# A change to a kernel

A Trainium2 kernel in Tile for eight cores. Each change is traced through the code before it is run; then its result is given, and at the end why.

## The inputs

From the reference program:

~~~python
D_MODEL = 1024
BATCH = 1
SEQ = 4096
DEPTH = 1
MEM_LEN = 256
EPS = 1e-6
LRU_WIDTH = D_MODEL
LRU_HEADS = 8
LRU_HEAD_DIM = LRU_WIDTH // LRU_HEADS
CONV_WIDTH = 4
LRU_C = 8.0
GLA_HEADS = 4
GLA_DV = D_MODEL // 8
GLA_DK = GLA_DV // 2
GLA_V_WIDTH = GLA_HEADS * GLA_DV
GLA_K_WIDTH = GLA_HEADS * GLA_DK
GLA_RANK = 16
GLA_TAU = 16.0
GLA_CHUNK = 64
XA_HEADS = 4
XA_HEAD_DIM = D_MODEL // 8
XA_WIDTH = XA_HEADS * XA_HEAD_DIM
MIX_WIDTH = LRU_WIDTH + GLA_V_WIDTH + XA_WIDTH
IN_SIZES = (LRU_WIDTH, GLA_K_WIDTH, GLA_K_WIDTH, GLA_V_WIDTH, GLA_RANK, XA_WIDTH, MIX_WIDTH)
IN_WIDTH = LRU_WIDTH + 2 * GLA_K_WIDTH + GLA_V_WIDTH + GLA_RANK + XA_WIDTH + MIX_WIDTH
kernel_name = "hybrid_rglru_gla_memxattn_parallel_heads"
_first_inputs = setup_float32
_narrow_inputs = setup_float32
~~~

The reference program's inputs, by name, type and shape, before any split over the cores:

~~~text
x: bfloat16 [1, 4096, 1024]
mem: bfloat16 [1, 256, 1024]
norm_g: bfloat16 [1, 1024]
mem_norm_g: bfloat16 [1, 1024]
w_in: bfloat16 [1, 1024, 4624]
conv_w: bfloat16 [1, 4, 1024]
conv_b: bfloat16 [1, 1024]
lru_w_a: bfloat16 [1, 8, 128, 128]
lru_b_a: bfloat16 [1, 8, 128]
lru_w_i: bfloat16 [1, 8, 128, 128]
lru_b_i: bfloat16 [1, 8, 128]
lru_lambda: bfloat16 [1, 1024]
gla_w_g2: bfloat16 [1, 16, 256]
gla_b_g: bfloat16 [1, 256]
gla_norm_g: bfloat16 [1, 512]
w_mem_kv: bfloat16 [1, 1024, 1024]
w_out: bfloat16 [1, 2048, 1024]
final_norm_g: bfloat16 [1024]
~~~

## The kernel

This version passes the check below.

~~~python
import contextlib
import numpy as np
import concourse.bass as bass
from concourse import mybir
from concourse.libnrt import PhysicalAddress, get_dma_mask_from_physical, logical_to_physical_core_id
ACT = mybir.ActivationFunctionType
ALU = mybir.AluOpType
AX = mybir.AxisListType
F32 = mybir.dt.float32
F32R = mybir.dt.float32r
BF16 = mybir.dt.bfloat16
F16 = mybir.dt.float16
U8 = mybir.dt.uint8
ALL = ("core_a", "core_b", "hbm")
GROUPS = [list(range(8))]
T = 512
NB = 4
EPS = 1e-6
def input_shard_spec():
    return {"x": (None, ALL, None), "w_mem_kv": (None, None, ALL)}
def _tables():
    import ml_dtypes
    ident = np.eye(128, dtype=np.float32)
    j = np.arange(128)[:, None]
    i = np.arange(128)[None, :]
    cm = np.tile((j <= i).astype(np.uint8)[:, None, :], (1, 4, 1)).reshape(128, 512)
    sm = np.ones((128, 512), np.float32)
    sm[:, ::128] = 0.0
    rk = np.zeros((8, 128, 88), np.float32)
    for p in range(8):
        rk[p, :, p] = 1.0
        if p > 0:
            rk[p, :, 8 + p - 1] = 1.0
        rk[p, :, 16:24] = (np.arange(8) < p)
        for r in range(8):
            for r2 in range(8):
                rk[p, :, 24 + r * 8 + r2] = 1.0 if r < r2 < p else 0.0
    return ident.astype(ml_dtypes.bfloat16), ident.astype(np.float16), cm, sm, rk
def kernel(tc, ins, outs):
    nc = tc.nc
    es = contextlib.ExitStack()
    with es:
        E = mybir.EngineType
        es.enter_context(tc.manual_schedule(engines={E.PE, E.Activation, E.DVE}))
        _body(tc, nc, es, ins, outs[0])
def _to_rank0(tc, cc, rec, src):
    for arm in tc.SwitchCoreId([mybir.EngineType.Pool], n=128):
        rank = arm.logical % 8
        group = [logical_to_physical_core_id(arm.logical - rank + r, arm.node_id_4, trn_type="TRN2") for r in range(8)]
        mask = get_dma_mask_from_physical(group[rank], group[0])
        pa = PhysicalAddress.from_phys(group[0])
        for n in range(2):
            cc.remote_dma(rec[:, rank, n * 512:(n + 1) * 512], src[:, n], remote_sem=cc.sems[n],
                          pid=pa.pnc, routing_id=pa.rid, dma_engine_mask=mask)
        if rank == 0:
            inc = sum(bin(get_dma_mask_from_physical(g, group[0])).count("1") for g in group)
            for n in range(2):
                cc.wait_inc(cc.sems[n], inc, acquire=[rec[:, :, n * 512:(n + 1) * 512]])
def _body(tc, nc, es, ins, out):
    ident_d, identh_d, cm_d, sm_d, rk_d = [nc.inline_tensor(a, name=f"tab{i}") for i, a in enumerate(_tables())]
    cst = es.enter_context(tc.sbuf_pool(name="cst", bufs=1))
    ps = es.enter_context(tc.psum_pool(name="ps", bufs=1))
    wpool = es.enter_context(tc.sbuf_pool(name="wp", bufs=5))
    wk = es.enter_context(tc.sbuf_pool(name="wk", bufs=2))
    lru_cm = tc.sbuf_pool(name="lru", bufs=1)
    lru = lru_cm.__enter__()
    early_cm = tc.sbuf_pool(name="early", bufs=1)
    early = early_cm.__enter__()
    def pt(shape, dt, tag, name):
        return ps.tile(shape, dt, tag=tag, bufs=4, name=name)
    xs = wpool.tile([128, NB, 1024], BF16, tag="w", name="xs")
    xv = ins["x"][0].rearrange("(b p) d -> p b d", p=128)
    for b in range(NB):
        nc.sync.dma_start(out=xs[:, b, :], in_=xv[:, b, :])
    eps_t = cst.tile([128, 1], F32, name="eps_t")
    nc.vector.memset(eps_t[:], EPS)
    warm = cst.tile([128, 1], F32, name="warm")
    nc.scalar.activation(warm[:], eps_t[:], ACT.Sqrt)
    ngr = cst.tile([8, 128], BF16, name="ngr")
    nc.scalar.dma_start(out=ngr[:], in_=ins["norm_g"][:].rearrange("o (k p) -> (o k) p", p=128))
    identh = cst.tile([128, 128], F16, name="identh")
    nc.scalar.dma_start(out=identh[:], in_=identh_d[:])
    ident = cst.tile([128, 128], BF16, name="ident")
    nc.scalar.dma_start(out=ident[:], in_=ident_d[:])
    win = ins["w_in"][0].rearrange("(k p) n -> p k n", p=128)
    def load_w(c0, n, parts=1):
        t = wpool.tile([128, 8, n], BF16, tag="w", name=f"w{c0}")
        s = n // parts
        for i in range(parts):
            nc.sync.dma_start(out=t[:, :, i * s:(i + 1) * s], in_=win[:, :, c0 + i * s:c0 + (i + 1) * s])
        return t
    wu = [load_w(0, 512, 2)]
    memx = wpool.tile([128, 2, 1024], BF16, tag="w", name="memx")
    nc.sync.dma_start(out=memx[:], in_=ins["mem"][0].rearrange("(b p) d -> p b d", p=128))
    wu.append(load_w(512, 512))
    wa = cst.tile([128, 8, 128], BF16, name="wa")
    wi = cst.tile([128, 8, 128], BF16, name="wi")
    nc.sync.dma_start(out=wa[:], in_=ins["lru_w_a"][0].rearrange("h i j -> i h j"))
    nc.sync.dma_start(out=wi[:], in_=ins["lru_w_i"][0].rearrange("h i j -> i h j"))
    wkv = cst.tile([128, 8, 128], BF16, name="wkv")
    nc.sync.dma_start(out=wkv[:], in_=ins["w_mem_kv"][0].rearrange("(k p) n -> p k n", p=128))
    wgl = cst.tile([128, 8, 16], BF16, name="wgl")
    prow = cst.tile([128, 128], BF16, name="prow")
    nc.gpsimd.memset(prow[:], 0.0)
    PO = {}
    r0 = 0
    def prm(name, ap, n):
        nonlocal r0
        nc.gpsimd.dma_start(out=prow[r0:r0 + n, :], in_=ap)
        PO[name] = r0
        r0 += n
    prm("mg", ins["mem_norm_g"][:].rearrange("o (k p) -> (o k) p", p=128), 8)
    prm("cb", ins["conv_b"][:].rearrange("o (k p) -> (o k) p", p=128), 8)
    prm("cw", ins["conv_w"][0].rearrange("w (k p) -> (w k) p", p=128), 32)
    prm("ba", ins["lru_b_a"][0], 8)
    prm("bi", ins["lru_b_i"][0], 8)
    prm("lam", ins["lru_lambda"][:].rearrange("o (k p) -> (o k) p", p=128), 8)
    prm("bg", ins["gla_b_g"][:].rearrange("o (k p) -> (o k) p", p=128), 2)
    prm("gn", ins["gla_norm_g"][:].rearrange("o (k p) -> (o k) p", p=128), 4)
    nc.gpsimd.dma_start(out=wgl[:], in_=win[:, :, 2048:2064])
    wg2 = cst.tile([16, 256], BF16, name="wg2")
    nc.gpsimd.dma_start(out=wg2[:], in_=ins["gla_w_g2"][0])
    kdz = cst.tile([128, 4, T], BF16, name="kdz")
    nc.gpsimd.memset(kdz[:], 0.0)
    att = cst.tile([128, 4, T], BF16, name="att")
    nc.gpsimd.memset(att[:], 0.0)
    sm = cst.tile([128, 512], F32, name="sm")
    nc.gpsimd.dma_start(out=sm[:], in_=sm_d[:])
    pid = nc.gpsimd.partition_id()
    rk = cst.tile([128, 88], F32, name="rk")
    nc.gpsimd.dma_start(out=rk[:], in_=rk_d[bass.ds(pid, 1), :, :].rearrange("o p f -> (o p) f"))
    cm = cst.tile([128, 512], U8, name="cm")
    nc.sync.dma_start(out=cm[:], in_=cm_d[:])
    wqk = load_w(1024, 512)
    wv = load_w(1536, 512)
    wgx = load_w(2064, 512)
    fng = cst.tile([128, 1024], BF16, name="fng")
    nc.sync.dma_start(out=fng[:], in_=ins["final_norm_g"][:].partition_broadcast(128))
    ones = cst.tile([128, 1], BF16, name="ones")
    nc.vector.memset(ones[:], 1.0)
    mhalf = cst.tile([128, 16], F32, name="mhalf")
    nc.vector.memset(mhalf[:], -0.5)
    sz = cst.tile([128, 4, 2, 128], BF16, name="sz")
    gam = cst.tile([128, 8], F32, name="gam")
    def rstd_of(ss, n):
        rs = wk.tile([128, 1], F32, tag="rs", bufs=4, name="rs")
        nc.scalar.activation(rs[:], ss, ACT.Sqrt, bias=eps_t[:], scale=1.0 / n)
        rr = wk.tile([128, 1], F32, tag="rr", bufs=8, name="rr")
        nc.vector.reciprocal(rr[:], rs[:])
        return rr
    def sumsq(src):
        junk = early.tile([128, 1024], BF16, tag="junk", bufs=1, name="junk")
        ss = wk.tile([128, 1], F32, tag="ss", bufs=4, name="ss")
        nc.scalar.activation(junk[:], src, ACT.Square, accum_out=ss[:])
        return rstd_of(ss[:], 1024)
    def scaled(src, rr):
        h = early.tile([128, 1024], F16, tag="h", bufs=2, name="h")
        nc.vector.tensor_scalar(h[:], src, rr[:], None, ALU.mult)
        return h
    def h_T(h):
        tp = pt([128, 8, 128], F16, "aux", "tp")
        for k in range(8):
            nc.tensor.transpose(tp[:, k, :], h[:, k * 128:(k + 1) * 128], identh[:])
        return tp
    def g_evac(tp, g, dst):
        g = g.unsqueeze(2).to_broadcast([128, 8, 128])
        nc.vector.tensor_tensor(dst, tp[:], g, ALU.mult)
    hT = cst.tile([128, 8, T], F16, name="hT")
    mT = early.tile([128, 8, 256], F16, name="mT")
    glr = cst.tile([16, T], BF16, name="glr")
    pu = [pt([128, T], F32, "mm", "pu") for _ in range(4)]
    def u_half(m, half):
        sl = slice(256 * half, 256 * half + 256)
        for k in range(8):
            nc.tensor.matmul(pu[m][:, sl], lhsT=wu[0][:, k, m * 128:(m + 1) * 128], rhs=hT[:, k, sl],
                             start=(k == 0), stop=(k == 7))
    par = cst.tile([128, 128], F32, name="par")
    srcs = [(xs[:, b, :], gam[:], hT[:, :, b * 128:(b + 1) * 128]) for b in range(NB)]
    srcs += [(memx[:, b, :], par[:, 0:8], mT[:, :, b * 128:(b + 1) * 128]) for b in range(2)]
    tps = {}
    wz = cst.tile([128, T], BF16, name="wz")
    nc.vector.memset(wz[:], 0.0)
    def warm_pe(n):
        for _ in range(n):
            nc.tensor.matmul(pu[3][:], lhsT=wz[:, 0:128], rhs=wz[:], start=True, stop=True)
    warm_pe(9)
    for b in range(NB):
        h = scaled(srcs[b][0], sumsq(srcs[b][0]))
        tps[b] = h_T(h)
        if b == 0:
            pn = pt([128, 8], F32, "aux", "pn")
            nc.tensor.matmul(pn[:], lhsT=ngr[:], rhs=identh[0:8, 0:8], start=True, stop=True)
        if b == 1:
            nc.vector.tensor_copy(gam[:], pn[:])
        if b > 0:
            g_evac(tps[b - 1], *srcs[b - 1][1:])
        if b < 3:
            warm_pe(1)
    for m in range(4):
        u_half(m, 0)
    g_evac(tps[3], *srcs[3][1:])
    pp = pt([128, 128], F32, "aux", "pp")
    nc.tensor.matmul(pp[:], lhsT=prow[:], rhs=identh[:], start=True, stop=True)
    nc.vector.tensor_copy(par[:], pp[:])
    hb = cst.tile([128, 16], F32, name="hb")
    nc.vector.tensor_scalar(hb[:], par[:, PO["ba"]:PO["ba"] + 16], 0.5, None, ALU.mult)
    nbg = cst.tile([128, 2], F32, name="nbg")
    nc.vector.tensor_scalar(nbg[:], par[:, PO["bg"]:PO["bg"] + 2], -1.0, None, ALU.mult)
    def col(name, k=0):
        return par[:, PO[name] + k:PO[name] + k + 1]
    def proj(w, off, n=128):
        p = pt([n, T], F32, "mm", "pmm")
        for k in range(8):
            nc.tensor.matmul(p[:], lhsT=w[:, k, off:off + n], rhs=hT[:, k, :], start=(k == 0), stop=(k == 7))
        return p
    uT = lru.tile([128, 8, 3 + T], BF16, name="uT")
    mlt = uT[:, :, 3:]
    uc = lru.tile([128, 8, T], BF16, tag="uc", name="uc")
    aa = lru.tile([128, 8, T], F32, name="aa")
    bx = lru.tile([128, 8, T], BF16, name="bx")
    sumr = cst.tile([128, 8], F32, name="sumr")
    hs = cst.tile([128, 24], BF16, name="hs")
    tcv = {}
    def uevac(m, p):
        nc.scalar.copy(uT[:, m, 3:], p[:])
        nc.gpsimd.tensor_copy(hs[:, 3 * m:3 * m + 3], uT[:, m, T:T + 3])
        w0 = PO["cw"] + m
        t = lru.tile([128, T], BF16, tag="tcv", bufs=3, name="tcv")
        nc.gpsimd.tensor_scalar(t[:, 3:], uT[:, m, 3:T], par[:, w0:w0 + 1], col("cb", m), ALU.mult, ALU.add)
        tcv[m] = t
    def conv(*ms):
        for kk in range(1, 4):
            for m in ms:
                w0 = PO["cw"] + m
                dst = uc[:, m, 3:] if kk == 3 else tcv[m][:, 3:]
                nc.vector.scalar_tensor_tensor(dst, uT[:, m, 3 + kk:kk + T], par[:, w0 + 8 * kk:w0 + 8 * kk + 1], tcv[m][:, 3:], ALU.mult, ALU.add)
    def gates(m):
        pr = pt([128, T], F32, "aux", "pr")
        nc.tensor.matmul(pr[:, 3:], lhsT=wa[:, m, :], rhs=uc[:, m, 3:], start=True, stop=True)
        pi = pt([128, T], F32, "aux", "pi")
        nc.tensor.matmul(pi[:, 3:], lhsT=wi[:, m, :], rhs=uc[:, m, 3:], start=True, stop=True)
        return pr, pi
    def tanhs(m, g):
        nc.scalar.activation(aa[:, m, 3:], g[0][:, 3:], ACT.Tanh, bias=hb[:, m:m + 1], scale=0.5, accum_out=sumr[:, m:m + 1])
        nc.scalar.activation(bx[:, m, 3:], g[1][:, 3:], ACT.Tanh, bias=hb[:, 8 + m:9 + m], scale=0.5)
    def bx0(m):
        nc.vector.scalar_tensor_tensor(bx[:, m, 3:], bx[:, m, 3:], 1.0, uc[:, m, 3:], ALU.add, ALU.mult)
    def exps(m):
        a2 = lru.tile([128, T], F32, tag="a2", bufs=2, name="a2")
        if m > 4:
            nc.scalar.activation(a2[:, 3:], aa[:, m, 3:], ACT.Exp, bias=cc2[:, m:m + 1], scale=cc2[:, m:m + 1])
        nc.scalar.activation(aa[:, m, 3:], aa[:, m, 3:], ACT.Exp, bias=cc1[:, m:m + 1], scale=cc1[:, m:m + 1])
        if m <= 4:
            nc.gpsimd.tensor_tensor(a2[:, 3:], aa[:, m, 3:], aa[:, m, 3:], ALU.mult)
        nc.gpsimd.tensor_scalar(mlt[:, m, 3:], a2[:, 3:], -0.25, 0.25, ALU.mult, ALU.add)
    spl = lru.tile([128, 2, T], F32, tag="spl", name="spl")
    for b in (4, 5):
        tps[b] = scaled(srcs[b][0], sumsq(srcs[b][0]))
    for m in range(4):
        u_half(m, 1)
        uevac(m, pu[m])
        if m == 1:
            conv(0, 1)
    for b in (4, 5):
        g_evac(h_T(tps[b]), *srcs[b][1:])
    conv(2, 3)
    pg = pt([16, T], F32, "aux", "pg")
    for k in range(8):
        nc.tensor.matmul(pg[:], lhsT=wgl[:, k, :], rhs=hT[:, k, :], start=(k == 0), stop=(k == 7))
    nc.scalar.copy(glr[:], pg[:])
    kvp = pt([128, 256], F32, "aux", "kvp")
    for k in range(8):
        nc.tensor.matmul(kvp[:], lhsT=wkv[:, k, :], rhs=mT[:, k, :], start=(k == 0), stop=(k == 7))
    kvs = cst.tile([128, 256], F32R, name="kvs")
    nc.scalar.copy(kvs[:], kvp[:])
    splam = cst.tile([128, 8], F32, name="splam")
    nc.scalar.activation(splam[:], par[:, PO["lam"]:PO["lam"] + 8], ACT.Softplus, scale=-1.0)
    cc1 = cst.tile([128, 8], F32, name="cc1")
    cc2 = cst.tile([128, 8], F32, name="cc2")
    nc.vector.tensor_scalar(cc2[:], splam[:], -8.0, None, ALU.mult)
    ccT = cst.tile([128, 8], F32, name="ccT")
    nc.vector.tensor_scalar(cc1[:], splam[:], -4.0, None, ALU.mult)
    nc.vector.tensor_scalar(ccT[:], splam[:], -4.0 * T, None, ALU.mult)
    for t in range(2):
        pl = pt([128, T], F32, "aux", "pl")
        nc.tensor.matmul(pl[:], lhsT=wg2[:, t * 128:(t + 1) * 128], rhs=glr[:], start=True, stop=True)
        nc.scalar.activation(spl[:, t, :], pl[:], ACT.Softplus, bias=nbg[:, t:t + 1], scale=-1.0)
    cum = cst.tile([128, 2, T], F32, name="cum")
    kva = cst.tile([128, 8, 256], F32R, name="kva")
    G = {}
    for m in range(4, 8):
        p = proj(wu[1], (m - 4) * 128)
        uevac(m, p)
        G[m - 4] = gates(m - 4)
        if m >= 5:
            tanhs(m - 5, G[m - 5])
        if m % 2:
            conv(m - 1, m)
    with tc.collective(replica_groups=GROUPS, shared_outs=[kva[:]], sems=1) as cc:
        inc = cc.remote_dma_broadcast_einops(kva[:], kvs[:], remote_sem=cc.sems[0], repeat="R p f -> S p R f")
        cc.wait_inc(cc.sems[0], inc, acquire=[kva[:]])
    hr = cst.tile([128, 8, 24], BF16, name="hr")
    with tc.collective(replica_groups=GROUPS, shared_outs=[hr[:]], sems=1) as cc:
        inc = cc.remote_dma_broadcast_einops(hr[:], hs[:], remote_sem=cc.sems[0], repeat="R p f -> S p R f")
        cc.wait_inc(cc.sems[0], inc, acquire=[hr[:]])
    for t in range(2):
        nc.vector.tensor_tensor_scan(cum[:, t, :], sm[:], spl[:, t, :], 0.0, ALU.mult, ALU.add)
    qs = lru.tile([128, 2, T], BF16, tag="qs", name="qs")
    ks = lru.tile([128, 2, T], BF16, tag="ks", name="ks")
    vs = cst.tile([128, 4, 512], BF16, name="vs")
    c4 = cum[:].rearrange("p t (c i) -> p t c i", i=128)
    dm = spl
    sdec = cst.tile([128, 3, 2, 4], F32, name="sdec")
    dml = wk.tile([128, 2, 4], F32, tag="dml", bufs=1, name="dml")
    eq = lru.tile([128, 2, T], BF16, tag="eq", name="eq")
    ek = lru.tile([128, 2, T], BF16, tag="ek", name="ek")
    ld = cst.tile([128, 2], F32, name="ld")
    qd = cst.tile([128, 2, T], BF16, name="qd")
    for i in range(4):
        if i == 0:
            tanhs(3, G[3])
        p = proj(wqk, 128 * i)
        G[4 + i] = gates(4 + i)
        if i < 2:
            nc.vector.tensor_scalar(qs[:, i, :], p[:], 0.125, None, ALU.mult)
        else:
            nc.vector.tensor_copy(ks[:, i - 2, :], p[:])
        tanhs(4 + i, G[4 + i])
        exps(i)
        if i == 0:
            nc.vector.tensor_tensor(dml[:], c4[:, :, :, 63], c4[:, :, :, 127], ALU.subtract)
            nc.vector.tensor_reduce(ld[:], c4[:, :, :, 127], AX.X, ALU.add)
            for t in range(2):
                nc.vector.tensor_tensor(dm[:, t, :].rearrange("p (c i) -> p c i", i=128), c4[:, t],
                                        c4[:, t, :, 63:64].to_broadcast([128, 4, 128]), ALU.subtract)
        if i == 1:
            nc.scalar.activation(sdec[:, 0], c4[:, :, :, 63], ACT.Exp, scale=-1.0 / 16)
            nc.scalar.activation(sdec[:, 1], dml[:], ACT.Exp, scale=1.0 / 16)
            nc.scalar.activation(sdec[:, 2], c4[:, :, :, 127], ACT.Exp, scale=-1.0 / 16)
        if i == 2:
            nc.scalar.activation(ek[:], dm[:], ACT.Exp, scale=1.0 / 16)
            nc.scalar.activation(eq[:], dm[:], ACT.Exp, scale=-1.0 / 16)
    def pv_tile(c):
        p = pt([128, T], F32, "mm", "pv")
        for k in range(8):
            nc.tensor.matmul(p[:], lhsT=hT[:, k, c * 128:(c + 1) * 128], rhs=wv[:, k, :], start=(k == 0), stop=(k == 7))
        nc.scalar.copy(vs[:, c, :], p[:])
    for t in range(2):
        for hh in range(2):
            sl = slice(64 * hh, 64 * hh + 64)
            nc.vector.tensor_tensor(kdz[sl, 2 * t + hh, :], ks[sl, t, :], ek[sl, t, :], ALU.mult)
    for t in range(2):
        nc.vector.tensor_tensor(qd[:, t, :], qs[:, t, :], eq[:, t, :], ALU.mult)
    pv_tile(0)
    exps(4)
    hsel = wk.tile([128, 24, 8], F32, tag="hsel", bufs=1, name="hsel")
    nc.vector.tensor_tensor(hsel[:], hr[:].rearrange("p r f -> p f r"),
                            rk[:, 8:16].unsqueeze(1).to_broadcast([128, 24, 8]), ALU.mult)
    halo = wk.tile([128, 24], F32, tag="halo", bufs=1, name="halo")
    nc.vector.tensor_reduce(halo[:], hsel[:], AX.X, ALU.add)
    nc.vector.tensor_copy(uT[:, :, 0:3], halo[:].rearrange("p (m c) -> p m c", c=3))
    ct = wk.tile([128, 2, 8, 3], F32, tag="ct", bufs=1, name="ct")
    def wcol(name, k=0, n=8):
        return par[:, PO[name] + k:PO[name] + k + n].unsqueeze(2).to_broadcast([128, n, 3])
    for kk in range(4):
        nc.vector.tensor_tensor(ct[:, 1], uT[:, :, kk:kk + 3], wcol("cw", 8 * kk), ALU.mult)
        nc.vector.tensor_tensor(ct[:, 0] if kk < 3 else uc[:, :, 0:3], ct[:, 1], wcol("cb") if kk == 0 else ct[:, 0], ALU.add)
    pv_tile(1)
    exps(5)
    pv_tile(2)
    exps(6)
    ph = pt([128, 2, 8, 3], F32, "aux", "ph")
    for m in range(8):
        nc.tensor.matmul(ph[:, 0, m, :], lhsT=wa[:, m, :], rhs=uc[:, m, 0:3], start=True, stop=True)
        nc.tensor.matmul(ph[:, 1, m, :], lhsT=wi[:, m, :], rhs=uc[:, m, 0:3], start=True, stop=True)
    nc.vector.scalar_tensor_tensor(ct[:].rearrange("p a m c -> p (a m) c"), ph[:].rearrange("p a m c -> p (a m) c"), 0.5,
                                   hb[:].unsqueeze(2).to_broadcast([128, 16, 3]), ALU.mult, ALU.add)
    exps(7)
    for m in range(8):
        bx0(m)
    nc.scalar.activation(ct[:, 0], ct[:, 0], ACT.Tanh)
    nc.scalar.activation(bx[:, :, 0:3], ct[:, 1], ACT.Tanh)
    ae = cst.tile([128, 8, 2], F32, name="ae")
    sr3 = wk.tile([128, 8], F32, tag="sr3", bufs=1, name="sr3")
    nc.vector.tensor_reduce(sr3[:], ct[:, 0], AX.X, ALU.add)
    nc.vector.tensor_tensor(sumr[:], sumr[:], sr3[:], ALU.add)
    apre = wk.tile([128, 8], F32, tag="apre", bufs=1, name="apre")
    nc.vector.tensor_tensor(apre[:], sumr[:], cc1[:], ALU.mult)
    nc.vector.tensor_tensor(apre[:], apre[:], ccT[:], ALU.add)
    nc.scalar.activation(ae[:, :, 0], apre[:], ACT.Exp)
    nc.vector.scalar_tensor_tensor(ct[:, 0], ct[:, 0], 1.0, cc1[:].unsqueeze(2).to_broadcast([128, 8, 3]), ALU.add, ALU.mult)
    nc.scalar.activation(aa[:, :, 0:3], ct[:, 0], ACT.Exp)
    nc.scalar.activation(ct[:, 1], ct[:, 0], ACT.Exp, scale=2.0)
    nc.vector.tensor_scalar(mlt[:, :, 0:3], ct[:, 1], -0.25, 0.25, ALU.mult, ALU.add)
    nc.vector.scalar_tensor_tensor(bx[:, :, 0:3], bx[:, :, 0:3], 1.0, uc[:, :, 0:3], ALU.add, ALU.mult)
    early_cm.__exit__(None, None, None)
    pv_tile(3)
    qx = cst.tile([128, 4, T], F32R, name="qx")
    def qx_tile(h):
        p = proj(wgx, h * 128)
        nc.scalar.copy(qx[:, h, :], p[:])
    krT = cst.tile([128, 2, 4, 128], BF16, name="krT")
    for t in range(2):
        tp = pt([128, 4, 128], F32, "aux", "ktp")
        for c in range(4):
            for hh in range(2):
                nc.tensor.matmul(tp[:, c, :], lhsT=kdz[:, 2 * t + hh, c * 128:(c + 1) * 128], rhs=ident[:], start=(hh == 0), stop=(hh == 1))
        nc.scalar.copy(krT[:, t], tp[:])
    kv = cst.tile([128, 4, 2, 128], BF16, name="kv")
    st = cst.tile([128, 2, 128], F32, name="st")
    gs = cst.tile([128, 130], F32, name="gs")
    gr = cst.tile([128, 8, 130], F32, name="gr")
    ar = cst.tile([128, 9, 16], F32, name="ar")
    nc.gpsimd.memset(ar[:, 0, :], 0.0)
    def local_scan(m):
        nc.scalar.activation(mlt[:, m, :], mlt[:, m, :], ACT.Sqrt)
        nc.vector.tensor_tensor(bx[:, m, :], bx[:, m, :], mlt[:, m, :], ALU.mult)
        hj = lru.tile([128, T], F32, tag="hj", bufs=1, name="hj")
        nc.vector.tensor_tensor_scan(hj[:], aa[:, m, :], bx[:, m, :], 0.0, ALU.mult, ALU.add)
        nc.gpsimd.tensor_copy(ae[:, m, 1:2], hj[:, T - 1:T])
    qx_tile(0)
    for m in range(4):
        local_scan(m)
    qx_tile(1)
    for m in range(4, 8):
        local_scan(m)
    for c in range(4):
        pk = pt([128, 2, 256], F32, "aux", "pk")
        for t in range(2):
            nc.tensor.matmul(pk[:, t, :], lhsT=krT[:, t, c, :], rhs=vs[:, c, t * 256:(t + 1) * 256], start=True, stop=True)
        for t in range(2):
            for hh in range(2):
                sl = slice(64 * hh, 64 * hh + 64)
                nc.scalar.activation(kv[sl, c, t, :], pk[sl, t, hh * 128:(hh + 1) * 128], ACT.Copy, scale=sdec[sl, 1, t, c:c + 1])
        if c == 1:
            qx_tile(2)
    qx_tile(3)
    with tc.collective(replica_groups=GROUPS, shared_outs=[ar[:, 1:9, :]], sems=1) as cc:
        inc = cc.remote_dma_broadcast_einops(ar[:, 1:9, :], ae[:].rearrange("p m e -> p (m e)"), remote_sem=cc.sems[0], repeat="R p f -> S p R f")
        cc.wait_inc(cc.sems[0], inc, acquire=[ar[:, 1:9, :]])
    for c in range(1, 4):
        for t in range(2):
            nc.vector.scalar_tensor_tensor(st[:, t, :], kv[:, 0, t, :] if c == 1 else st[:, t, :], sdec[:, 2, t, c:c + 1], kv[:, c, t, :], ALU.mult, ALU.add)
    nc.vector.tensor_copy(gs[:, 0:128].bitcast(BF16), st[:].rearrange("p t v -> p (t v)"))
    nc.vector.tensor_copy(gs[:, 128:130], ld[:])
    with tc.collective(replica_groups=GROUPS, shared_outs=[gr[:]], sems=1) as cc:
        inc = cc.remote_dma_broadcast_einops(gr[:], gs[:], remote_sem=cc.sems[0], repeat="R p f -> S p R f")
        cc.wait_inc(cc.sems[0], inc, acquire=[gr[:]])
    sg = cst.tile([128, 16, T], BF16, name="sg")
    wg = {i: load_w(2576 + 512 * i, 512) for i in (2, 0, 1, 3)}
    def gproj(m):
        return proj(wg[m // 4], (m % 4) * 128)
    def silu(m, p):
        nc.scalar.activation(sg[:, m, :], p[:], ACT.Silu)
    for m in (8, 9, 10, 11, 0, 1):
        silu(m, gproj(m))
    arv = ar[:, 0:8, :].rearrange("p r (m e) -> p m r e", e=2)
    sA = wk.tile([128, 8, 8], F32, tag="sA", bufs=1, name="sA")
    sE = wk.tile([128, 8, 8], F32, tag="sE", bufs=1, name="sE")
    nc.vector.tensor_copy(sA[:], arv[:, :, :, 0])
    nc.vector.tensor_copy(sE[:], arv[:, :, :, 1])
    sH = wk.tile([128, 8, 8], F32, tag="sH", bufs=1, name="sH")
    nc.vector.tensor_tensor_scan(sH[:].rearrange("p m r -> p (m r)"), sA[:].rearrange("p m r -> p (m r)"),
                                 sE[:].rearrange("p m r -> p (m r)"), 0.0, ALU.mult, ALU.add)
    nc.vector.tensor_tensor(sH[:], sH[:], rk[:, 0:8].unsqueeze(1).to_broadcast([128, 8, 8]), ALU.mult)
    h0 = cst.tile([128, 8], F32, name="h0")
    nc.vector.tensor_reduce(h0[:], sH[:], AX.X, ALU.add)
    def rescan(m):
        hh_ = lru.tile([128, T], BF16, tag="hh", bufs=2, name="hh_")
        nc.vector.tensor_tensor_scan(hh_[:], aa[:, m, :], bx[:, m, :], h0[:, m:m + 1], ALU.mult, ALU.add)
        nc.gpsimd.tensor_tensor(sg[:, m, :], hh_[:], sg[:, m, :], ALU.mult)
    rescan(0)
    rescan(1)
    for m in (2, 3):
        silu(m, gproj(m))
    for h in range(4):
        pa = pt([128, T], F32, "aux", "pa")
        for c in range(4):
            cs = slice(c * 128, c * 128 + 128)
            nc.tensor.matmul(pa[:, cs], lhsT=kdz[:, h, cs], rhs=qd[:, h // 2, cs], start=True, stop=True)
        nc.vector.copy_predicated(att[:, h, :], cm[:], pa[:])
    rescan(2)
    ldr = wk.tile([128, 2, 8], F32, tag="ldr", bufs=1, name="ldr")
    nc.vector.tensor_copy(ldr[:].rearrange("p t r -> p r t"), gr[:, :, 128:130])
    wl = wk.tile([128, 2, 8, 8], F32, tag="wl", bufs=1, name="wl")
    for t in range(2):
        nc.vector.tensor_tensor(wl[:, t], rk[:, 24:88].rearrange("p (r s) -> p r s", s=8),
                                ldr[:, t, :].unsqueeze(1).to_broadcast([128, 8, 8]), ALU.mult)
    wr = wk.tile([128, 2, 8], F32, tag="wr", bufs=1, name="wr")
    nc.vector.tensor_reduce(wr[:], wl[:], AX.X, ALU.add)
    nc.scalar.activation(wr[:], wr[:], ACT.Exp, scale=-1.0 / 16)
    rescan(3)
    nc.vector.tensor_tensor(wr[:], wr[:], rk[:, 16:24].unsqueeze(1).to_broadcast([128, 2, 8]), ALU.mult)
    s_in = wk.tile([128, 2, 128], F32, tag="s_in", bufs=1, name="s_in")
    for r in range(7):
        for t in range(2):
            g = gr[:, r, t * 64:(t + 1) * 64].bitcast(BF16)
            if r == 0:
                nc.vector.tensor_scalar(s_in[:, t, :], g, wr[:, t, 0:1], None, ALU.mult)
            else:
                nc.vector.scalar_tensor_tensor(s_in[:, t, :], g, wr[:, t, r:r + 1], s_in[:, t, :], ALU.mult, ALU.add)
    for c in range(4):
        for t in range(2):
            nc.scalar.activation(sz[:, c, t, :], s_in[:, t, :], ACT.Copy, scale=sdec[:, 0, t, c:c + 1])
            if c < 3:
                nc.vector.scalar_tensor_tensor(s_in[:, t, :], s_in[:, t, :], sdec[:, 2, t, c:c + 1], kv[:, c, t, :], ALU.mult, ALU.add)
    vb = lru.tile([128, 4, 256], BF16, tag="qs", name="vb")
    nc.gpsimd.tensor_copy(vb[:], kva[:, 4:8, :])
    for m in (4, 5, 6, 7):
        silu(m, gproj(m))
    rescan(4)
    rescan(5)
    osb = lru.tile([128, 4, T], BF16, tag="spl", name="osb")
    osq = lru.tile([128, 8, T], BF16, tag="uc", name="osq")
    pss = pt([128, 4, 4], F32, "aux", "pss")
    def gla_out(h):
        po = pt([128, T], F32, "aux", "po")
        hl = slice(64 * (h % 2), 64 * (h % 2) + 64)
        for c in range(4):
            cs = slice(c * 128, c * 128 + 128)
            nc.tensor.matmul(po[:, cs], lhsT=sz[hl, c, h // 2, :], rhs=qd[hl, h // 2, cs], start=(c == 0), stop=False)
        for c in range(4):
            cs = slice(c * 128, c * 128 + 128)
            nc.tensor.matmul(po[:, cs], lhsT=vs[:, c, h * 128:(h + 1) * 128], rhs=att[:, h, cs], start=False, stop=(c == 3))
        nc.scalar.activation(osq[:, h], po[:], ACT.Square, scale=128 ** -0.5)
        nc.vector.scalar_tensor_tensor(osb[:, h], po[:], col("gn", h), sg[:, 8 + h, :], ALU.mult, ALU.mult)
    def pss_mm(h):
        for c in range(4):
            nc.tensor.matmul(pss[:, h, c:c + 1], lhsT=osq[:, h, c * 128:(c + 1) * 128], rhs=ones[:], start=True, stop=True)
    for h in range(3):
        gla_out(h)
    p = gproj(12)
    gla_out(3)
    for h in range(4):
        pss_mm(h)
    silu(12, p)
    vmm = cst.tile([128, 2, 4, 128], BF16, name="vmm")
    pvt = pt([128, 2, 4, 128], BF16, "aux", "pvt")
    for h in range(4):
        for mb in range(2):
            nc.tensor.transpose(pvt[:, mb, h, :], vb[:, h, mb * 128:(mb + 1) * 128], ident[:])
    nc.scalar.copy(vmm[:], pvt[:])
    ms = wk.tile([128, 16], F32, tag="ms", bufs=1, name="ms")
    nc.vector.tensor_scalar(ms[:], pss[:].rearrange("p h c -> p (h c)"), EPS, None, ALU.add)
    rst = wk.tile([128, 16], F32, tag="rst", bufs=1, name="rst")
    nc.gpsimd.tensor_tensor(rst[:], ms[:], mhalf[:], ALU.pow)
    rsb = wk.tile([128, 16], BF16, tag="rsb", bufs=1, name="rsb")
    nc.gpsimd.tensor_copy(rsb[:], rst[:])
    def gla_norm(h):
        pb = pt([128, T], F32, "aux", "pb")
        for c in range(4):
            nc.tensor.matmul(pb[:, c * 128:(c + 1) * 128], lhsT=rsb[:, 4 * h + c:4 * h + c + 1].to_broadcast([128, 128]), rhs=ident[:], start=True, stop=True)
        nc.vector.tensor_tensor(sg[:, 8 + h, :], osb[:, h], pb[:], ALU.mult)
    for m in (13, 14, 15):
        silu(m, gproj(m))
    wo = []
    wov = ins["w_out"][0].rearrange("(k p) n -> p k n", p=128)
    for i in range(4):
        w = wpool.tile([128, 4, 1024], BF16, tag="w", name=f"wo{i}")
        nc.sync.dma_start(out=w[:], in_=wov[:, 4 * i:4 * i + 4, :])
        wo.append(w)
    sc = 128 ** -0.5
    def xa_scores(b):
        pe4 = late.tile([128, 4, 256], BF16, tag="pe", bufs=2, name="pe4") if b else lru.tile([128, 4, 256], BF16, tag="eq", name="pe4")
        nm = wk.tile([128, 4], F32, tag="nm", bufs=2, name="nm")
        nmx = wk.tile([128, 4], F32, tag="nmx", bufs=2, name="nmx")
        sums = wk.tile([128, 4], F32, tag="sums", bufs=2, name="sums")
        rsm = wk.tile([128, 4], F32, tag="rsm", bufs=2, name="rsm")
        pscrs = []
        for hp in range(2):
            pscr = pt([128, 2, 256], F32, "aux", "pscr")
            for i in range(2):
                nc.tensor.matmul(pscr[:, i, :], lhsT=qx[:, 2 * hp + i, b * 128:(b + 1) * 128], rhs=kva[:, 2 * hp + i, :], start=True, stop=True)
            nc.vector.tensor_reduce(nm[:, 2 * hp:2 * hp + 2], pscr[:], AX.X, ALU.max)
            nc.vector.tensor_scalar(nmx[:, 2 * hp:2 * hp + 2], nm[:, 2 * hp:2 * hp + 2], -sc, None, ALU.mult)
            pscrs.append(pscr)
        for h in range(4):
            nc.scalar.activation(pe4[:, h, :], pscrs[h // 2][:, h % 2, :], ACT.Exp, bias=nmx[:, h:h + 1], scale=sc, accum_out=sums[:, h:h + 1])
        for hp in range(2):
            nc.vector.reciprocal(rsm[:, 2 * hp:2 * hp + 2], sums[:, 2 * hp:2 * hp + 2])
            for h in (2 * hp, 2 * hp + 1):
                nc.vector.tensor_scalar(pe4[:, h, :], pe4[:, h, :], rsm[:, h:h + 1], None, ALU.mult)
        return pe4
    def xa_T(pes, b):
        ptT = pt([128, 4, 2, 128], BF16, "aux", "ptT")
        for h in range(4):
            for mb in range(2):
                nc.tensor.transpose(ptT[:, h, mb, :], pes[:, h, mb * 128:(mb + 1) * 128], ident[:])
        pT = late.tile([128, 4, 2, 128], BF16, tag="pT", bufs=2, name="pT") if b else lru.tile([128, 4, 2, 128], BF16, tag="ek", name="pT")
        nc.scalar.copy(pT[:], ptT[:])
        return pT
    def xa_pv(b, pT):
        pxo = pt([128, 4, 128], F32, "aux", "pxo")
        for h in range(4):
            for mb in range(2):
                nc.tensor.matmul(pxo[:, h, :], lhsT=vmm[:, mb, h, :], rhs=pT[:, h, mb, :], start=(mb == 0), stop=(mb == 1))
        bs = slice(b * 128, b * 128 + 128)
        nc.vector.tensor_tensor(sg[:, 12:16, bs], pxo[:], sg[:, 12:16, bs], ALU.mult)
    def op_mm(p, b, n, k0, k1):
        bs = slice(b * 128, b * 128 + 128)
        for k in range(k0, k1):
            nc.tensor.matmul(p[:], lhsT=sg[:, k, bs], rhs=wo[k // 4][:, k % 4, n * 512:(n + 1) * 512], start=(k == 0), stop=(k == 15))
    pes = xa_scores(0)
    rescan(6)
    gla_norm(0)
    gla_norm(1)
    gla_norm(2)
    gla_norm(3)
    rescan(7)
    pT = xa_T(pes, 0)
    xa_pv(0, pT)
    lru_cm.__exit__(None, None, None)
    late = es.enter_context(tc.sbuf_pool(name="late", bufs=1, reuse_waits="tile"))
    xr = late.tile([128, NB, 1024], BF16, name="xr")
    nc.sync.dma_start(out=xr[:], in_=xv)
    ov = out[0].rearrange("(r b p) d -> b p r d", r=8, p=128)
    for b in range(NB):
        z = late.tile([128, 1024], F32, tag="z", bufs=2, name="z")
        zf = late.tile([128, 1024], F32, tag="zf", bufs=2, name="zf")
        zo = late.tile([128, 2, 512], BF16, tag="zo", bufs=2, name="zo")
        rec = late.tile([128, 8, 1024], BF16, tag="rec", bufs=2, name="rec")
        sz2 = wk.tile([128, 2], F32, tag="sz2", bufs=2, name="sz2")
        pz = [pt([128, T], F32, "mm", "pz") for _ in range(2)]
        more = b < NB - 1
        for n in range(2):
            ns = slice(n * 512, (n + 1) * 512)
            if n == 0:
                op_mm(pz[0], b, 0, 0, 6)
                if more:
                    pes = xa_scores(b + 1)
                op_mm(pz[0], b, 0, 6, 16)
            else:
                op_mm(pz[1], b, 1, 0, 8)
                if more:
                    pT = xa_T(pes, b + 1)
                op_mm(pz[1], b, 1, 8, 14)
                if more:
                    xa_pv(b + 1, pT)
                op_mm(pz[1], b, 1, 14, 16)
            nc.vector.tensor_tensor(z[:, ns], pz[n][:], xr[:, b, ns], ALU.add)
            jk = late.tile([128, 512], BF16, tag="jk", bufs=2, name="jk")
            nc.scalar.activation(jk[:], z[:, ns], ACT.Square, scale=1.0 / 32, accum_out=sz2[:, n:n + 1])
            nc.vector.tensor_tensor(zf[:, ns], z[:, ns], fng[:, ns], ALU.mult)
        ssz = wk.tile([128, 1], F32, tag="ssz", bufs=2, name="ssz")
        nc.vector.tensor_scalar(ssz[:], sz2[:, 0:1], sz2[:, 1:2], EPS, ALU.add, ALU.add)
        rr = wk.tile([128, 1], F32, tag="rr", bufs=8, name="rr")
        nc.gpsimd.tensor_tensor(rr[:], ssz[:], mhalf[:, 0:1], ALU.pow)
        nc.vector.tensor_scalar(zo[:, 0], zf[:, 0:512], rr[:], None, ALU.mult)
        nc.scalar.activation(zo[:, 1], zf[:, 512:1024], ACT.Copy, scale=rr[:])
        with tc.collective(replica_groups=GROUPS, shared_outs=[rec[:]], sems=2, alternate_barrier_sems=True) as cc:
            _to_rank0(tc, cc, rec, zo)
        for arm in tc.SwitchCoreId([mybir.EngineType.SP], n=128):
            if arm.logical % 8 == 0:
                for n in range(2):
                    nc.sync.dma_start(out=ov[b][:, :, n * 512:(n + 1) * 512], in_=rec[:, :, n * 512:(n + 1) * 512])
~~~

## The check

Each version is built for the chip and then run in the instruction-level simulator with its race detector on. The run must end, and the outputs must be finite and agree with the reference within bounds. A version can fail by a data race, a semaphore race, a deadlock, NaN or inf, wrong values, a read of memory that it has not written, or a refusal by the build. The simulator fills memory that was never written with NaN and refuses most reads of bytes that still belong to an earlier tile. Tile gives a tile its slot at its first write; tiles of one tag take their slots in the order in which the code first writes them, while other ready work may be reordered; a deadlock over slots is found when the kernel is built. The race detector takes semaphore waits and drains, with what follows from them, as order. Queue order serves between TensorE's matmuls and transposes, except in the row-tile case below; on another engine it does not order a compute instruction's write after an earlier compute instruction's read, whatever the distance. It also counts as data races, when nothing orders them, two engines on one PSUM bank and 32-partition quadrant, reads included; two matmuls from different row tiles of one tiling mode into one bank and quadrant; and two Pool instructions in which different Q7 cores both read or both write the same 16 partitions, the cores being counted from each operand's start partition. A wait on an engine's compute instruction covers its earlier compute instructions. Most reads of SBUF or PSUM bytes last written under another tensor's name are refused, padding included.

## Change 1, to the kernel above

~~~diff
--- before.py
+++ after.py
@@ -100,13 +100,12 @@
     wkv = cst.tile([128, 8, 128], BF16, name="wkv")
     nc.sync.dma_start(out=wkv[:], in_=ins["w_mem_kv"][0].rearrange("(k p) n -> p k n", p=128))
     wgl = cst.tile([128, 8, 16], BF16, name="wgl")
-    prow = cst.tile([128, 128], BF16, name="prow")
-    nc.gpsimd.memset(prow[:], 0.0)
+    prow = [cst.tile([48, 128], BF16, name=f"prow{i}") for i in range(2)]
     PO = {}
     r0 = 0
     def prm(name, ap, n):
         nonlocal r0
-        nc.gpsimd.dma_start(out=prow[r0:r0 + n, :], in_=ap)
+        nc.gpsimd.dma_start(out=prow[r0 // 48][r0 % 48:r0 % 48 + n, :], in_=ap)
         PO[name] = r0
         r0 += n
     prm("mg", ins["mem_norm_g"][:].rearrange("o (k p) -> (o k) p", p=128), 8)
@@ -174,7 +173,7 @@
         for k in range(8):
             nc.tensor.matmul(pu[m][:, sl], lhsT=wu[0][:, k, m * 128:(m + 1) * 128], rhs=hT[:, k, sl],
                              start=(k == 0), stop=(k == 7))
-    par = cst.tile([128, 128], F32, name="par")
+    par = cst.tile([128, 48], F32, name="par")
     srcs = [(xs[:, b, :], gam[:], hT[:, :, b * 128:(b + 1) * 128]) for b in range(NB)]
     srcs += [(memx[:, b, :], par[:, 0:8], mT[:, :, b * 128:(b + 1) * 128]) for b in range(2)]
     tps = {}
@@ -183,9 +182,17 @@
     def warm_pe(n):
         for _ in range(n):
             nc.tensor.matmul(pu[3][:], lhsT=wz[:, 0:128], rhs=wz[:], start=True, stop=True)
+    par2 = cst.tile([128, 38], F32, name="par2")
+    def params(i, dst):
+        n = dst.shape[1]
+        pp = pt([128, n], F32, "aux", "pp")
+        nc.tensor.matmul(pp[:], lhsT=prow[i][0:n, :], rhs=identh[0:n, 0:n], start=True, stop=True)
+        nc.vector.tensor_copy(dst[:], pp[:])
     warm_pe(9)
     for b in range(NB):
         h = scaled(srcs[b][0], sumsq(srcs[b][0]))
+        if b == 3:
+            u_half(0, 0)
         tps[b] = h_T(h)
         if b == 0:
             pn = pt([128, 8], F32, "aux", "pn")
@@ -194,20 +201,17 @@
             nc.vector.tensor_copy(gam[:], pn[:])
         if b > 0:
             g_evac(tps[b - 1], *srcs[b - 1][1:])
-        if b < 3:
+        if b < 2:
             warm_pe(1)
-    for m in range(4):
+    for m in range(1, 4):
         u_half(m, 0)
     g_evac(tps[3], *srcs[3][1:])
-    pp = pt([128, 128], F32, "aux", "pp")
-    nc.tensor.matmul(pp[:], lhsT=prow[:], rhs=identh[:], start=True, stop=True)
-    nc.vector.tensor_copy(par[:], pp[:])
-    hb = cst.tile([128, 16], F32, name="hb")
-    nc.vector.tensor_scalar(hb[:], par[:, PO["ba"]:PO["ba"] + 16], 0.5, None, ALU.mult)
-    nbg = cst.tile([128, 2], F32, name="nbg")
-    nc.vector.tensor_scalar(nbg[:], par[:, PO["bg"]:PO["bg"] + 2], -1.0, None, ALU.mult)
-    def col(name, k=0):
-        return par[:, PO[name] + k:PO[name] + k + 1]
+    params(0, par)
+    for b in (4, 5):
+        tps[b] = scaled(srcs[b][0], sumsq(srcs[b][0]))
+    def col(name, k=0, n=1):
+        i = PO[name] + k
+        return par[:, i:i + n] if i < 48 else par2[:, i - 48:i - 48 + n]
     def proj(w, off, n=128):
         p = pt([n, T], F32, "mm", "pmm")
         for k in range(8):
@@ -254,27 +258,25 @@
             nc.gpsimd.tensor_tensor(a2[:, 3:], aa[:, m, 3:], aa[:, m, 3:], ALU.mult)
         nc.gpsimd.tensor_scalar(mlt[:, m, 3:], a2[:, 3:], -0.25, 0.25, ALU.mult, ALU.add)
     spl = lru.tile([128, 2, T], F32, tag="spl", name="spl")
-    for b in (4, 5):
-        tps[b] = scaled(srcs[b][0], sumsq(srcs[b][0]))
+    pg = pt([16, T], F32, "aux", "pg")
     for m in range(4):
         u_half(m, 1)
         uevac(m, pu[m])
         if m == 1:
             conv(0, 1)
+    for k in range(8):
+        nc.tensor.matmul(pg[:], lhsT=wgl[:, k, :], rhs=hT[:, k, :], start=(k == 0), stop=(k == 7))
+    nc.scalar.copy(glr[:], pg[:])
+    params(1, par2)
+    hb = cst.tile([128, 16], F32, name="hb")
+    nc.vector.tensor_scalar(hb[:], col("ba", 0, 16), 0.5, None, ALU.mult)
+    nbg = cst.tile([128, 2], F32, name="nbg")
+    nc.vector.tensor_scalar(nbg[:], col("bg", 0, 2), -1.0, None, ALU.mult)
     for b in (4, 5):
         g_evac(h_T(tps[b]), *srcs[b][1:])
     conv(2, 3)
-    pg = pt([16, T], F32, "aux", "pg")
-    for k in range(8):
-        nc.tensor.matmul(pg[:], lhsT=wgl[:, k, :], rhs=hT[:, k, :], start=(k == 0), stop=(k == 7))
-    nc.scalar.copy(glr[:], pg[:])
-    kvp = pt([128, 256], F32, "aux", "kvp")
-    for k in range(8):
-        nc.tensor.matmul(kvp[:], lhsT=wkv[:, k, :], rhs=mT[:, k, :], start=(k == 0), stop=(k == 7))
-    kvs = cst.tile([128, 256], F32R, name="kvs")
-    nc.scalar.copy(kvs[:], kvp[:])
     splam = cst.tile([128, 8], F32, name="splam")
-    nc.scalar.activation(splam[:], par[:, PO["lam"]:PO["lam"] + 8], ACT.Softplus, scale=-1.0)
+    nc.scalar.activation(splam[:], col("lam", 0, 8), ACT.Softplus, scale=-1.0)
     cc1 = cst.tile([128, 8], F32, name="cc1")
     cc2 = cst.tile([128, 8], F32, name="cc2")
     nc.vector.tensor_scalar(cc2[:], splam[:], -8.0, None, ALU.mult)
@@ -287,10 +289,16 @@
         nc.scalar.activation(spl[:, t, :], pl[:], ACT.Softplus, bias=nbg[:, t:t + 1], scale=-1.0)
     cum = cst.tile([128, 2, T], F32, name="cum")
     kva = cst.tile([128, 8, 256], F32R, name="kva")
+    kvs = cst.tile([128, 256], F32R, name="kvs")
     G = {}
     for m in range(4, 8):
         p = proj(wu[1], (m - 4) * 128)
         uevac(m, p)
+        if m == 5:
+            kvp = pt([128, 256], F32, "aux", "kvp")
+            for k in range(8):
+                nc.tensor.matmul(kvp[:], lhsT=wkv[:, k, :], rhs=mT[:, k, :], start=(k == 0), stop=(k == 7))
+            nc.scalar.copy(kvs[:], kvp[:])
         G[m - 4] = gates(m - 4)
         if m >= 5:
             tanhs(m - 5, G[m - 5])
@@ -361,7 +369,7 @@
     nc.vector.tensor_copy(uT[:, :, 0:3], halo[:].rearrange("p (m c) -> p m c", c=3))
     ct = wk.tile([128, 2, 8, 3], F32, tag="ct", bufs=1, name="ct")
     def wcol(name, k=0, n=8):
-        return par[:, PO[name] + k:PO[name] + k + n].unsqueeze(2).to_broadcast([128, n, 3])
+        return col(name, k, n).unsqueeze(2).to_broadcast([128, n, 3])
     for kk in range(4):
         nc.vector.tensor_tensor(ct[:, 1], uT[:, :, kk:kk + 3], wcol("cw", 8 * kk), ALU.mult)
         nc.vector.tensor_tensor(ct[:, 0] if kk < 3 else uc[:, :, 0:3], ct[:, 1], wcol("cb") if kk == 0 else ct[:, 0], ALU.add)
~~~

### Trace

1. The diff, in order.
- `prow` becomes two tiles `[48, 128]`, and the Pool memset of `prow` goes. The DMA target becomes `prow[r0 // 48][r0 % 48:...]`.
- `par` shrinks to 48 columns.
- New `par2` `[128, 38]` and `params(i, dst)`, which does one matmul into an `aux` PSUM tile and one DVE copy.
- `u_half(0, 0)` moves into trip b == 3, `warm_pe(1)` drops its b == 2 trip, and the later loop starts at m = 1.
- `params(0, par)` replaces the old `pp` block. The scaling of memory blocks 4 and 5 moves up, and `col` picks a tile by index.
- The `pg` matmuls move behind the `u_half(m, 1)` loop, followed by `params(1, par2)`, `hb` and `nbg`.
- `splam` reads through `col`.
- The `kvp` block moves into trip m == 5.
- `wcol` goes through `col`.

2. Offsets of the parameter rows, run by hand. `prm` gives mg 0..7, cb 8..15, cw 16..47, ba 48..55, bi 56..63, lam 64..71, bg 72..73, gn 74..77; the final `r0` is 78. The tile changes at 48, exactly where cw ends, so no group straddles the two tiles. First trip: mg goes to `prow[0][0:8]`. Middle: cw goes to `prow[0][16:48]`. Then ba goes to `prow[1][0:8]`, bi to 8:16, lam to 16:24, bg to 24:26. Last: gn, r0 = 74, goes to `prow[1][26:30]`. All 48 rows of `prow[0]` are written. Of `prow[1]`, rows 0..29 are written, and rows 30..47 are not.

3. Is every row that `params` reads written? The call `params(0, par)` has `n = dst.shape[1]` = 48 and reads `prow[0][0:48]`, all of it written by DMA. The call `params(1, par2)` takes n from `par2 = cst.tile([128, 38], F32, name="par2")`, so n = 38 and the matmul reads `lhsT=prow[i][0:n, :]` = `prow[1][0:38, :]`. Rows 30..37 are among those reads, eight rows of 128 bf16 values. Step 2 has the last writer end at row 29.

4. Does anything else write rows 30..37 of `prow[1]`? The only former cover was `nc.gpsimd.memset(prow[:], 0.0)`, which the hunk deletes and does not replace. The other writers of `prow` are the eight `prm` calls, already counted: 8 + 8 + 8 + 2 + 4 = 30 for the second tile. `cst` is a one-buffer pool opened first, with each tile under its own name, so no printed line leaves earlier data there under this name. These bytes are simply unwritten.

5. What would the unwritten rows do? The contraction runs over 38 partitions. Each output column c sums `prow[1][k, p] * identh[k, c]` over k = 0..37, and for k ≥ 30 the left factor is the NaN fill. A zero of the identity times NaN is NaN, so all 38 columns of `pp`, and not just the last eight, are spoiled. `nc.vector.tensor_copy(dst[:], pp[:])` carries them to `par2`, then to `hb`, `nbg` and `splam`. No mask stands between. The read itself is the origin, on every schedule and on every core.

6. Column choice in `col`. For cb and cw the index stays below 48: the largest is `wcol("cw", 24)`, 16 + 24 = 40 to 48, which ends inside `par`. `par[:, w0 + 8 * kk:...]` in `conv` reaches 16 + 7 + 24 = 47. `col("ba", 0, 16)` is `par2[:, 0:16]`, lam is 16:24, bg 24:26, gn 26:30. The indices are right; no reader wants columns 30..37.

7. `u_half(0, 0)` at b == 3: is `hT[:, :, 0:256]` ready? Block 0 is evacuated in trip b = 1 and block 1 in trip b = 2, both written ahead of this call, and the dependency is a traced tile access. It writes `pu[0]`, while the warm matmuls write only `pu[3]`, whose `u_half(3, 0)` still comes later. TensorE keeps program order there, and the k = 0 matmul starts its group anew. The later `range(1, 4)` does not repeat m = 0.

8. Slots of `h`: with two buffers, tiles for blocks 4 and 5 take the slots of blocks 2 and 3. Their readers, `h_T` for b = 2 and 3, precede in PE order and wait on nothing later. No cycle appears.

9. Does `kvp` at m == 5 exhaust the four `aux` slots? Written in order: pr and pi of gates(0), kvp, then pr and pi of gates(1), which makes five. The fifth needs a release. kvp's reader `nc.scalar.copy(kvs[:], kvp[:])` and the readers of gates(0), `tanhs(0, ...)`, depend on PE work already issued, so ACT can reach them while PE stands at the fifth tile. `kvs` is written before the collective that sends it, and `mT` is complete from the block 4 and 5 evacuations.

10. `pg` gets its `pt` call early but its first write only after the loop, with no other `aux` tile first written between. Its matmuls read `hT` of all four blocks and `wgl`, both written earlier. Operands of `params` start at partition 0, and the bf16 against fp16 pairing equals that of the `ngr` matmul, with fp32 output into one bank of at most 192 bytes. Nothing here is refused by a rule that the Trainium skill states.

11. Weighing. Steps 6 to 10 leave no order or slot fault. Step 3 is certain: the second parameter matmul takes eight rows of `prow[1]` that no instruction writes, since 38 was given where 30 rows exist and the zero fill is gone. The consequence would also be NaN through `par2`, but the first thing met is the read of unwritten memory. The forecast is a failure by that read, with NaN as the alternative name for the same event.

Verdict before the run: it reads memory that it has not written, or goes out of bounds (chance of passing: 3 in 100).

### Result

The version read memory that it had not written, or went out of bounds.

~~~text
concourse.bass_interp.WorkerFailure: Worker process crashed during simulation: 1 (exit code 1), 2 (exit code 1), 3 (exit code 1), 4 (exit code 1), 5 (exit code 1), 6 (exit code 1), 7 (exit code 1), 8 (exit code 1)
Worker 1 raised RuntimeError: Attempt to read data for sbuf tensor prow1_144 (id: 20) accessed memory that's partially uninitialized
(The other workers' errors are in this exception's `raised`, and on stderr.)
~~~

## Trying a fix

Steps 3 to 5 of the trace found this fault. The message's sbuf tensor prow1_144 is `prow[1]`, and all eight workers stop on it: `params(1, par2)` takes n = 38 from `par2`, while the `prm` calls write rows 0 to 29 only. The repair must make n equal to 30.

~~~diff
--- before.py
+++ after.py
@@ -183,5 +183,5 @@
         for _ in range(n):
             nc.tensor.matmul(pu[3][:], lhsT=wz[:, 0:128], rhs=wz[:], start=True, stop=True)
-    par2 = cst.tile([128, 38], F32, name="par2")
+    par2 = cst.tile([128, 30], F32, name="par2")
     def params(i, dst):
         n = dst.shape[1]
~~~

With `par2` 30 columns wide, the matmul reads `prow[1][0:30]` and `identh[0:30, 0:30]`, all written. The last reader, `col("gn", 3)`, takes column 29, so no index leaves `par2`, and the space needed shrinks. The remaining risk is a fault that the early stop hid: the moved `pg`, `kvp` and scaling of blocks 4 and 5. Steps 6 to 10 hold on a second reading, which leaves passing likely. Chance of passing: 88 in 100.

The patched version passed the check.

The run confirms that with `par2` 30 columns wide the version passes, moved blocks included; the patched version was not run on a chip. The patch cures the fault and gives up nothing. Two claims go too far. "all eight workers stop on it": the text gives only Worker 1's error, and for the rest "exit code 1". "must make n equal to 30": a zero fill of `prow[1]` before its DMAs would also cover rows 30 to 37.

## Why change 1 failed

The rule is the check's own: most reads of memory the version has not written are refused, this matmul's `lhsT` included. Before the change, `nc.gpsimd.memset(prow[:], 0.0)` had filled the unused rows of the full 128-row contraction with zeros, so its length did not have to match the rows loaded.

On a chip (not run) the eight rows would hold leftover bytes. Each is multiplied by a zero of the identity in the 30 useful columns, so finite leftovers add nothing there; a NaN or Inf bit pattern would spoil every column. No printed line or page fixes what those bytes hold, so harm there is unclear.

The trace in hindsight. The forecast was right, and steps 2 to 4 decided it. Step 5's spread of NaN to all 38 columns follows from the contraction but was not reached, the read being refused first.

The count in step 9 holds: its five `aux` tiles are pr, pi, kvp, pr and pi. The patched version keeps the moved `u_half(0, 0)`, the early `pg` tile and the `kvp` block, so the doubts of steps 7 to 10 are settled as harmless for the check.

To carry over. When a zero-filled staging tile is cut into smaller tiles and its memset dropped, add up the rows the loads write into each piece and compare that sum with the row count of the matmul operand, here taken from the destination's column count.
